# A change to a kernel

A Trainium2 kernel in raw Bass. Each change is traced through the code before it is run; then its result is given, and at the end why.

## The inputs

From the reference program:

~~~python
D_MODEL = 1024
BATCH = 1
SEQ = 256
DEPTH = 2
N_MIXERS = 2
D_FF = 4 * D_MODEL
NORM_EPS = 1e-6
GLA_HEADS = 4
GLA_DK = D_MODEL // 2 // GLA_HEADS
GLA_DV = D_MODEL // GLA_HEADS
GLA_GATE_RANK = 16
GLA_TAU = 16.0
GLA_CHUNK = 64
GLA_IN = 2 * GLA_HEADS * GLA_DK + 2 * D_MODEL + GLA_GATE_RANK
DIFF_HEADS = 8
DIFF_DH = D_MODEL // DIFF_HEADS // 2
DIFF_DV = 2 * DIFF_DH
DIFF_IN = 3 * D_MODEL
ROPE_THETA = 500000.0
ROPE_DIM = DIFF_DH // 4
Q_BLOCK = 128
N_GLA = (DEPTH + 1) // 2
N_DIFF = DEPTH // 2
EPS = 1e-6
BLOCK = 128
RET_HEADS = D_MODEL // 256
RET_DK = 256
RET_DV = 2 * RET_DK
RET_QK = RET_HEADS * RET_DK
RET_V = RET_HEADS * RET_DV
RET_IN = 2 * RET_QK + 2 * RET_V
ROPE_BASE = 10000.0
SB_HEADS = D_MODEL // 64
SB_DH = 64
SB_IN = 3 * SB_HEADS * SB_DH
D_FF_2 = 2816
CONV_W = 3
_drawn_inputs = setup_inputs
def setup_inputs(seed=0):
    out = dict(first_inputs(seed))
    for name, value in second_inputs(seed + 1).items():
        if name != "x":
            out[name + "_2"] = value
    return out
def setup_inputs(seed=0):
    import zlib
    import numpy as np
    out = dict(_drawn_inputs(seed))
    spreads = {}
    factors = {'gla_b_a': 3.28,
     'gla_b_r': 8.0,
     'gla_norm_g': 3.488,
     'diff_subln_g': 3.161,
     'sb_norm_2': 5.107,
     'ffn_norm_2': 3.095,
     'ffn_conv_b_2': 3.135,
     'final_norm_2': 2.82}
    for name, (base, spread) in spreads.items():
        noise = np.random.default_rng([zlib.crc32(name.encode()), seed]).standard_normal(out[name].shape)
        drawn = base * np.exp(spread * noise) if base else spread * noise
        out[name] = __import__('jax').numpy.asarray(drawn.astype(out[name].dtype))
    for name, factor in factors.items():
        out[name] = (out[name] * factor).astype(out[name].dtype)
    return out
~~~

## The kernel

This version passes the check below. Parts that the changes do not touch are left out, as marked.

~~~python
import math
import numpy as np
import concourse.bass as bass
from concourse import mybir
from contextlib import ExitStack
P = 128
T = 256
TT = T // P
D = 1024
KT = D // P
DEPTH = 2
F_MLP = 4 * D
EPS = 1e-6
GH_, GDK, GDV, GCH = 4, 128, 256, 64
GRANK, GTAU = 16, 16.0
# ... lines 16 to 20 left out
FT = F_FFN // P
# ... lines 22 to 24 left out
LAMBDA_INIT = 0.8 - 0.6 * math.exp(-0.3)
NEG = -2.0 ** 100
ROUND = 1.5 * 2.0 ** 23
TURN = (6.28125, 0.0019350051879882812, 3.0199159819e-07)
PI32 = 3.1415925
UNITS = F_MLP // 256
MLP_UNROLL, MLP_BODIES = 4, 3
GROUPS = FT // 2
C_GV, C_GQ, C_GK, C_GR, C_GO = 0, 4, 6, 8, 12
C_M0 = 16
C_DQ = C_M0 + 2 * UNITS
C_DK, C_DV, C_DO = C_DQ + 4, C_DQ + 8, C_DQ + 12
C_M1 = C_DQ + 16
C_RQ = C_M1 + 2 * UNITS
C_RK, C_RV, C_RG, C_RO = C_RQ + 4, C_RQ + 8, C_RQ + 16, C_RQ + 24
C_F0 = C_RQ + 32
C_SQ = C_F0 + 3 * GROUPS
C_SK, C_SV, C_SO = C_SQ + 4, C_SQ + 8, C_SQ + 12
C_F1 = C_SQ + 16
NCHUNK = C_F1 + 3 * GROUPS
SH_T, SC_T, GA_T, SH_C, SC_C, GA_C = range(6)
ADA_PARTS = 6 * DEPTH
ADA_STEPS = ADA_PARTS * KT
ADA_RING = 4
# ... lines 49 to 60 left out
S_CAUS = S_SCAN + T
S_SBM = S_CAUS + 2 * P
S_NU = S_SBM + P
S_NO = S_NU + P
S_INVF = S_NO + P
S_ONE = S_INVF + ROPE_DIM // 2
S_HALF = S_ONE + 1
NSHP = S_HALF + 8
# ... lines 69 to 76 left out
def build(nc, x_d, pos_d, stream_d, ada_d, cols_d, shp_d, retc_d, wa_d, wa2_d, br_d, gng_d, lam_d, sub_d,
# ... lines 78 to 83 left out
    with ctx:
# ... lines 85 to 99 left out
        shp = sb("shp", [P, NSHP])
# ... lines 101 to 106 left out
        lamc = sb("lamc", [P, 4])
        rope = sb("rope", [P, 2, TT, ROPE_DIM // 2])
        posi = sb("posi", [P, TT], i32)
# ... lines 110 to 112 left out
        stat = sb("stat", [P, 2, 16])
# ... lines 114 to 130 left out
        g_wa = at("g_wa", 5120, [KT * GRANK])
        g_wah = at("g_wah", 5248, [KT * GRANK], f32r)
# ... lines 133 to 163 left out
        ang = at("ang", 10752, [4, TT, 8])
# ... lines 165 to 186 left out
        ada_in = [sem(f"ada_in{i}") for i in range(ADA_RING)]
        ada_more = [sem(f"ada_more{i}") for i in range(ADA_RING)]
# ... lines 189 to 195 left out
        shp_in = sem("shp_in")
        x_in = sem("x_in")
        small_in = sem("small_in")
# ... lines 199 to 220 left out
        wah_done = sem("wah_done")
# ... lines 222 to 224 left out
        z_done = sem("z_done")
# ... lines 226 to 279 left out
        ang_done = sem("ang_done")
        rope_done = sem("rope_done")
        lam_sum = sem("lam_sum")
        lam_exp = sem("lam_exp")
# ... lines 284 to 289 left out
        (TR_N0, TR_GO, TR_N1, TR_N2, TR_DO, TR_N3, TR_N4, TR_RA, TR_RB, TR_N5, TR_N6, TR_N7) = range(12)
# ... lines 291 to 311 left out
        def ffn_chunk(c0, g, part):
            if part == 2:
                return c0 + 3 * GROUPS - 1 if g == GROUPS - 1 else ffn_chunk(c0, g + 1, 1) + 1
# ... lines 315 to 320 left out
            k = ap.shape[1]
            return ap.rearrange("p (o k) -> p o k", o=1).to_broadcast([P, n, k])
# ... lines 323 to 330 stand in the diff
                    if part:
# ... lines 332 to 337 stand in the diff
                sp.dma_start(raw[:, c, :], stream_d[c * P:(c + 1) * P, :]).then_inc(raw_in[c], 16)
            with sp.Fori(1, NCHUNK // NSLOT) as i:
                for s in range(NSLOT):
                    sp.wait_ge(lo_done[s], i)
                    sp.dma_start(raw[:, s, :], stream_d[bass.ds((i * NSLOT + s) * P, P), :]).then_inc(raw_in[s], 16)
            for c in range(NCHUNK - NCHUNK % NSLOT, NCHUNK):
                s, v = slot_visit(c)
                sp.wait_ge(lo_done[s], v)
                sp.dma_start(raw[:, s, :], stream_d[c * P:(c + 1) * P, :]).then_inc(raw_in[s], 16)
            for t in range(TT):
                sp.wait_ge(fin_done, 1 + t)
                sp.dma_start(out_d[t * P:(t + 1) * P, :], xn[:, t, :]).then_inc(out_in, 16)
            sp.wait_ge(out_in, 16 * TT)
        @block.gpsimd
        def _(pool):
            pc = Count(pool_chain)
            for dst, src in ((posi[:, :], pos_d), (lamv[:, :], lam_d), (gng[:, :], gng_d), (sub[:, :], sub_d),
                             (g_wa[:, :], wa_d), (g_w2[0:GRANK, :], wa2_d), (row[:, :], br_d)):
                pool.dma_start(dst, src).then_inc(small_in, 16)
# ... lines 357 to 364 left out
            def ada_load(s):
                pool.wait_ge(ada_step, s - ADA_RING + 1)
                pool.dma_start(ada[:, s % ADA_RING, :], ada_d[s * P:(s + 1) * P, :]).then_inc(ada_more[s % ADA_RING], 16)
            pool.wait_ge(shp_in, 16)
# ... lines 369 to 374 left out
            for s in range(2 * KT + ADA_RING, 5 * KT):
                ada_load(s)
            for h in range(GH_):
                pool.wait_ge(gsq_done, 2 * h + 2)
                inverse_rms(stat[:, 1, 2 * h:2 * h + 2], stat[:, 0, 2 * h:2 * h + 2], 2, GDV).then_inc(grs_done, 1)
            norm(1)
            with pool.Fori(0, MLP_BODIES) as i:
                for k in range(KT):
                    pool.wait_ge(ada_step, i * KT + (5 * KT + k - ADA_RING + 1))
# ... lines 384 to 395 stand in the diff
            pool.dma_start(retc[:, :], retc_d).then_inc(retc_in, 16)
            pool.wait_ge(ada_mm, ADA_PARTS)
# ... lines 398 to 401 left out
            for h in range(RH_):
                pool.wait_ge(rsq, 2 * h + 2)
                inverse_rms(stat[:, 1, 2 * h:2 * h + 2], stat[:, 0, 2 * h:2 * h + 2], 2, RDV).then_inc(rrs, 1)
# ... lines 405 to 407 left out
        def _(act):
            ac = Count(act_chain)
            def hi(c):
                if not isinstance(c, tuple) and c >= NCHUNK:
                    return
                s, v = slot_visit(c)
                act.wait_ge(raw_in[s], v * 16 + 16)
                if isinstance(c, tuple) or v:
                    act.wait_ge(used[s], v)
                act.activation(w_hi[:, s, :], raw[:, s, :], ACT.Copy).then_inc(hi_done[s], 1)
# ... lines 418 to 439 left out
            def split_stage(stage, dst):
                for b in range(4):
                    act.wait_ge(tr_done, 4 * stage + b + 1)
                    act.activation(dst[:, 2 * b:2 * b + 2, :].rearrange("p k t -> p (k t)"), ps[:, 4 + b, :],
                                   ACT.Copy).then_inc(hh_done, 1)
            def read_y(y, dst, scale=1.0, func=ACT.Copy):
# ... lines 446 to 449 left out
            def gate_row(g):
                act.wait_ge(gate_mm, g + 1)
                for j in range(2):
                    last = act.activation(row[:, j * 512:(j + 1) * 512], ps[:, 6 + j, :], ACT.Copy, scale=-1.0)
                last.then_inc(gate_done, 1)
            act.wait_ge(cols_in, 16)
# ... lines 456 to 470 stand in the diff
            hi(0)
            act.wait_ge(gsc_done, 1)
            norm_rows(TR_N0, lambda kt: gsc[:, kt:kt + 1], lambda kt: mod[:, SH_T * KT + kt:SH_T * KT + kt + 1])
            for c in range(1, NSLOT):
                hi(c)
            act.wait_ge(abs_done, 1)
            ac.inc(act.activation(g_t[:, :, :], g_t[:, :, :], ACT.Exp, scale=-1.0))
            act.wait_ge(act_chain, ac.n)
            act.activation(g_t[:, :, :], g_t[:, :, :], ACT.Ln, bias=shp[:, S_ONE:S_ONE + 1]).then_inc(ln_done, 1)
            hi(C_GV + 4)
            hi(C_GV + 5)
# ... lines 482 to 486 left out
            act.activation(g_es[:, :, :], g_t[:, :, :], ACT.Exp, scale=1.0 / GTAU).then_inc(eb_done, 1)
# ... lines 488 to 491 left out
            for b in range(2):
                act.wait_ge(kt_mm, b + 1)
                act.activation(g_kst[:, 2 * b:2 * b + 2, :, :].rearrange("p h t k -> p (h t k)"), ps[:, 6 + b, :],
                               ACT.Copy).then_inc(kst_done, 1)
# ... lines 496 to 501 left out
            for h in range(GH_):
                act.wait_ge(go_mm, h + 1)
                for t in range(TT):
                    k = 2 * h + t
                    act.activation(h_hi[:, k, :], ps[:, h, t * GDV:(t + 1) * GDV], ACT.Square,
                                   accum_out=stat[:, 0, k:k + 1]).then_inc(gsq_done, 1)
# ... lines 508 to 546 left out
            def d_features(dst, n):
                for b in range(4):
                    act.wait_ge(dtr, n + b + 1)
                    act.activation(dst[:, 2 * b:2 * b + 2, :].rearrange("p k t -> p (k t)"), ps[:, 4 + b, :],
                                   ACT.Copy).then_inc(dtr_act, 1)
            for c in range(C_DQ, C_DQ + 3):
                hi(c + 4)
            read_y(Y_DQ, d_q, DDH ** -0.5)
            for c in range(C_DQ + 3, C_DK + 3):
                hi(c + 4)
            read_y(Y_DK, d_k)
            hi(C_DK + 7)
            d_features(d_qt, 0)
            hi(C_DV + 4)
# ... lines 561 to 568 stand in the diff
                for i in range(2):
                    for t, first, n in ((1, 0, 2 * P), (0, 2 * P, P)):
                        k = 2 * i + t
                        last = act.activation(d_p[:, r, i, first:first + n], ps[:, d_bank(h) + i, first:first + n],
                                              ACT.Exp, bias=d_st[:, r, 0, k:k + 1], accum_out=d_st[:, r, 1, k:k + 1])
                last.then_inc(ds_exp, 1)
            def d_out(h):
                act.wait_ge(do_mm, h + 1)
                out = ps[:, 0, (h % 2) * T:(h % 2 + 1) * T].rearrange("p (t k) -> p t k", t=TT)
                for t in range(TT):
                    act.activation(h_lo[:, 2 * (h % 2) + t, 0:DDV], out[:, t, :], ACT.Square,
                                   accum_out=stat[:, 0, 2 * h + t:2 * h + t + 1])
# ... lines 581 to 586 stand in the diff
                    act.wait_ge(da_done, h + 1)
                    d_exp(h + 3)
            split_stage(TR_DO, h_hi)
            for c in range(C_DO, C_DO + 3):
                hi(c + 4)
            gate_row(2)
            act.wait_ge(gsc_done, 4)
            norm(3, X_DIFF, TR_N3, C_DO + 7, lambda kt: gsc[:, 3 * KT + kt:3 * KT + kt + 1],
# ... lines 595 to 597 left out
            norm(5, X_FG, TR_N4, C_RQ + 3, lambda kt: cols[:, COL_RET + kt:COL_RET + kt + 1], None)
# ... lines 599 to 611 left out
            for k in range(TT * RH_):
                act.wait_ge(ro_mm, k + 1)
                junk = (h_hi if k < 4 else h_lo)[:, 2 * (k % 4):2 * (k % 4) + 2, :].rearrange("p k t -> p (k t)")
                act.activation(junk, ps[:, k % 4, :], ACT.Square, accum_out=stat[:, 0, k:k + 1]).then_inc(rsq, 1)
# ... lines 616 to 620 left out
            def ffn(layer, c0):
                def last_tap(g, value):
                    G = GROUPS * layer + g
                    act.wait_ge(*multiplied(ffn_chunk(c0, g, value)))
                    if g >= 2:
                        act.wait_ge(hid_done, 2 * UNITS + G - 1)
# ... lines 627 to 633 left out
                for g in range(GROUPS):
                    last_tap(g, 0)
                    hi(c)
                    act.wait_ge(cg_dve, GROUPS * layer + g + 1)
# ... lines 638 to 641 left out
                    if g:
                        hi(c)
                        c += 1
            ffn(0, C_F0)
            norm(7, X_F0, TR_N6, C_SQ + 3, lambda kt: cols[:, COL_SB + kt:COL_SB + kt + 1], None)
            for n in range(2 * KT // 2):
                act.wait_ge(*multiplied(C_SQ + n))
                dst, m = (s_q, n) if n < 4 else (s_k, n - 4)
                act.activation(dst[:, 2 * m:2 * m + 2, :].rearrange("p k t -> p (k t)"), ps[:, 4 + n % 4, :], ACT.Copy,
                               scale=SDH ** -0.5 if n < 4 else 1.0).then_inc(c_act, 1)
                hi(C_SQ + n + 4)
# ... lines 653 to 659 stand in the diff
                ln = s_b[:, p % 3, 0, :, :]
                if p >= 3:
# ... lines 662 to 664 left out
                ac.inc(act.activation(ln, ln, ACT.Exp, scale=-1.0))
                act.wait_ge(act_chain, ac.n)
                act.activation(ln, ln, ACT.Ln, bias=shp[:, S_ONE:S_ONE + 1]).then_inc(sln, 1)
            def s_exp(p):
                act.wait_ge(e_mm, p + 1)
                act.activation(s_b[:, p % 3, 0, :, :], ps[:, s_bank(p):s_bank(p) + 2, 0:3 * P], ACT.Exp)\
                    .then_inc(sexp, 1)
            def s_out(p):
                act.wait_ge(so_mm, p + 1)
# ... lines 674 to 679 stand in the diff
                    s_out(p - 1)
# ... lines 681 to 683 left out
            for c in range(C_SO, C_SO + 3):
                hi(c + 4)
            norm(8, X_SB, TR_N7, C_SO + 7, lambda kt: cols[:, COL_FFN + KT + kt:COL_FFN + KT + kt + 1], None)
# ... lines 687 to 689 left out
        def _(dve):
            dc = Count(dve_chain)
            def link(instruction):
                dc.inc(instruction)
                dve.wait_ge(dve_chain, dc.n)
            def lo(c):
                if not isinstance(c, tuple) and c >= NCHUNK:
                    return
                s, v = slot_visit(c)
                dve.wait_ge(hi_done[s], v + 1)
                dve.tensor_tensor(w_lo[:, s, :], raw[:, s, :], w_hi[:, s, :].bitcast(f32), ALU.subtract)\
                    .then_inc(lo_done[s], 1)
# ... lines 702 to 711 left out
            def steps(first, n):
                for s in range(first, first + n):
                    if s % KT == 0:
                        dve.wait_ge(ada_mm, s // KT)
                    add_step(s, s % KT, s % ADA_RING, ada_more, 16 * ((s - 2 * KT) // ADA_RING + 1))
            def finish_part(p, bank):
                dve.wait_ge(ada_mm, p + 1)
                dve.tensor_tensor(mod[:, p * KT:(p + 1) * KT], ps[:, bank, 0:KT],
                                  cols[:, COL_ADAB + p * KT:COL_ADAB + (p + 1) * KT], ALU.add).then_inc(mod_done, 1)
# ... lines 721 to 744 left out
            def split_stage(stage, dst, src_hi):
                for b in range(4):
                    dve.wait_ge(hh_done, 4 * stage + b + 1)
                    dve.tensor_tensor(dst[:, 2 * b:2 * b + 2, :].rearrange("p k t -> p (k t)"), ps[:, 4 + b, :],
                                      src_hi[:, 2 * b:2 * b + 2, :].rearrange("p k t -> p (k t)").bitcast(f32),
                                      ALU.subtract).then_inc(hl_done, 1)
            def make_diag(p):
                dve.wait_ge(mod_done, p + 1)
                for kt in range(KT):
                    last = dve.tensor_scalar(diag[:, kt, :], ident, mod[:, p * KT + kt:p * KT + kt + 1], None, ALU.mult)
                last.then_inc(diag_done, 1)
            def add_gated(y, g):
                dve.wait_ge(gate_done, g + 1)
                for b in range(4):
# ... lines 759 to 762 left out
                    dve.tensor_tensor(x[:, b // 2, half], x[:, b // 2, half], xn[:, b // 2, half], ALU.add)\
# ... lines 764 to 812 stand in the diff
            for h in range(GH_):
                last = dve.tensor_scalar(g_z[:, h, :], ps[:, 6 + h // 2, (h % 2) * T:(h % 2 + 1) * T],
                                         cols[:, COL_BA + h:COL_BA + h + 1], None, ALU.add)
            last.then_inc(z_done, 1)
            dve.wait_ge(z_done, 1)
# ... lines 818 to 821 left out
            link(dve.tensor_scalar(g_z[:, :, :], g_z[:, :, :], 0.0, None, ALU.min))
# ... lines 823 to 836 left out
            steps(2 * KT + 4, 4)
            dve.wait_ge(eb_done, 1)
            dve.wait_ge(qzero, 1)
            for n in range(2):
                dve.wait_ge(*multiplied(C_GQ + n))
                for f in range(2):
# ... lines 843 to 845 left out
                    for c in range(2):
                        last = dve.scalar_tensor_tensor(g_q[:, h, :, c, c * GCH:(c + 1) * GCH], src[:, :, c, :],
# ... lines 848 to 856 stand in the diff
                dve.tensor_tensor(flat(g_ki), ps[:, 4 + n, :], flat(g_en), ALU.mult)
                dve.tensor_tensor(flat(g_ks), ps[:, 4 + n, :], flat(g_es), ALU.mult).then_inc(c_dve, 1)
# ... lines 859 to 867 stand in the diff
                                  ps[:, 4 + b, :].rearrange("p (a k) -> p a k", a=4),
                                  bcast(shp[:, S_GLAM:S_GLAM + P], 4), ALU.mult).then_inc(sm_done, 1)
            def state(h):
# ... lines 871 to 875 left out
                link(dve.tensor_copy(st[:, 0, :], kv[0]))
                link(dve.scalar_tensor_tensor(st[:, 1, :], st[:, 0, :], el[:, 4 * h + 1:4 * h + 2], kv[1],
# ... lines 878 to 889 stand in the diff
                dve.tensor_tensor(g_r[:, b // 2, half], ps[:, b, :], row[:, half], ALU.add).then_inc(y_dve, 1)
# ... lines 891 to 894 left out
            link(last)
            for h in range(GH_):
# ... lines 897 to 899 left out
                for t in range(TT):
                    last = dve.scalar_tensor_tensor(g_o[:, t, h * GDV:(h + 1) * GDV], ps[:, h, t * GDV:(t + 1) * GDV],
                                                    stat[:, 1, 2 * h + t:2 * h + t + 1],
# ... lines 903 to 917 stand in the diff
                def unit(u, par):
# ... lines 919 to 922 left out
                    dve.tensor_tensor(hid_lo[:, par, :, :].rearrange("p f t -> p (f t)"), m_sq[:, par, :],
                                      hid_hi[:, par, :, :].rearrange("p f t -> p (f t)").bitcast(f32), ALU.subtract)\
# ... lines 925 to 932 left out
                with dve.Fori(0, MLP_BODIES) as it:
                    for j in range(MLP_UNROLL):
                        unit(it * MLP_UNROLL + (B + 2 + j), j % 2)
                        for q in range(2):
                            c = c0 + 7 + 2 * j + q
                            lo((c % NSLOT, it * 2 + c // NSLOT))
                            if with_ada and j < 2:
                                for k in (4 * j + 2 * q, 4 * j + 2 * q + 1):
                                    if k == 0:
                                        dve.wait_ge(ada_mm, it + 5)
                                    add_step(it * KT + (5 * KT + k), k, k % ADA_RING, ada_more,
                                             it * 32 + 16 * ((3 * KT + k) // ADA_RING + 1))
                    if with_ada:
                        dve.wait_ge(ada_mm, it + 6)
                        dve.tensor_tensor(mod[:, bass.ds(it * KT + 5 * KT, KT)], ps[:, 6, 0:KT],
                                          cols[:, bass.ds(it * KT + (COL_ADAB + 5 * KT), KT)], ALU.add)\
                            .then_inc(mod_done, 1)
                c = c0 + 7 + 2 * MLP_UNROLL * MLP_BODIES
                make_diag(6 * layer + GA_C)
# ... lines 952 to 964 stand in the diff
                x1, x2 = v[:, :, :, 0:8], v[:, :, :, 8:16]
# ... lines 966 to 976 left out
                link(each(ALU.mult, r[3], a1, sin))
                each(ALU.subtract, a1, r[0], r[1])
                each(ALU.add, a2, r[2], r[3]).then_inc(done, 1)
                dve.wait_ge(done, 1)
            for e in range(3):
                lo(C_DQ + e + 4)
                steps(8 * KT + 2 * e, 2)
            lo(C_DQ + 7)
            steps(8 * KT + 6, 2)
            dve.wait_ge(rope_done, 1)
            dve.wait_ge(*(y_read(Y_DQ, 3)))
# ... lines 988 to 1003 stand in the diff
                m = d_st[:, r, 0, :].rearrange("p (i t) -> p i t", i=2)
                dve.tensor_reduce(m[:, :, 1], ps[:, b:b + 2, 0:2 * P], AX, ALU.max, negate=True)
                dve.tensor_reduce(m[:, :, 0], ps[:, b:b + 2, 2 * P:3 * P], AX, ALU.max, negate=True).then_inc(ds_max, 1)
            def d_combine(h):
                r, par = h % 3, h % 2
                dve.wait_ge(ds_exp, h + 1)
                link(dve.reciprocal(d_st[:, r, 2, :], d_st[:, r, 1, :]))
                link(dve.tensor_scalar(d_st[:, r, 2, 2:4], d_st[:, r, 2, 2:4], lamc[:, 0:1], None, ALU.mult))
# ... lines 1012 to 1039 left out
            for h in range(DH_):
                d_transposed(h)
                if h + 1 < DH_:
                    d_combine(h + 1)
                if h + 3 < DH_:
# ... lines 1045 to 1064 stand in the diff
            dve.wait_ge(rstd_done, 5)
            dve.wait_ge(fg_in, 16)
            for t in range(TT):
                dve.scalar_tensor_tensor(x[:, t, :], x[:, t, :], rstd[:, t:t + 1], acc[:, :], ALU.mult, ALU.mult)\
# ... lines 1069 to 1074 stand in the diff
                dst, h = (r_q, n) if n < RH_ else (r_k, n - RH_)
                dve.wait_ge(*multiplied(C_RQ + n))
# ... lines 1077 to 1080 left out
                dve.tensor_tensor(dst[:, 2 * h, :], r_t[:, 0, 0, :], r_t[:, 1, 1, :], ALU.subtract)
                dve.tensor_tensor(dst[:, 2 * h + 1, :], r_t[:, 1, 0, :], r_t[:, 0, 1, :], ALU.add)\
                    .then_inc(rqk_done, 1)
                dve.wait_ge(rqk_done, n + 1)
                lo(C_RQ + n + 4)
# ... lines 1086 to 1093 left out
            for h in range(RH_):
                dve.wait_ge(rrs, h + 1)
                for t in range(TT):
                    k = 2 * h + t
                    g = r_g[:, t, h * RDV:(h + 1) * RDV]
                    dve.scalar_tensor_tensor(g, ps[:, k % 4, :], stat[:, 1, k:k + 1], g, ALU.mult, ALU.mult)\
# ... lines 1100 to 1106 stand in the diff
                    dve.wait_ge(*y_written(y, b))
                    half = slice((b % 2) * 512, (b % 2 + 1) * 512)
                    dve.tensor_tensor(x[:, b // 2, half], x[:, b // 2, half], ps[:, b, :], ALU.add).then_inc(x_done, 1)
# ... lines 1110 to 1115 stand in the diff
                    G = GROUPS * layer + g
                    dve.wait_ge(cv_act if value else cg_act, G + 1)
                    for back in (1, 2):
                        for f in range(2):
# ... lines 1120 to 1122 left out
                            last = dve.scalar_tensor_tensor(v, src, cols[:, k:k + 1], v, ALU.mult, ALU.add)
                        if back == 1:
                            link(last)
                    last.then_inc(cv_dve if value else cg_dve, 1)
                c = c0 + 4
                for g in range(GROUPS):
                    G = GROUPS * layer + g
# ... lines 1130 to 1135 left out
                    link(dve.tensor_tensor(f_p[:, par, :, :], f_cv[:, par, 0, :, :], f_cv[:, par, 1, :, :], ALU.mult))
                    link(dve.tensor_copy(hid_hi[:, par, :, :], f_p[:, par, :, :]))
                    dve.tensor_tensor(hid_lo[:, par, :, :], f_p[:, par, :, :], hid_hi[:, par, :, :].bitcast(f32),
# ... lines 1139 to 1153 stand in the diff
                if p >= 3:
                    dve.wait_ge(e_mm, p - 2)
                dve.scalar_tensor_tensor(s_b[:, p % 3, 1, :, :], ps[:, s_bank(p):s_bank(p) + 2, 0:3 * P], 0.0,
                                         s_b[:, p % 3, 0, :, :], ALU.max, ALU.add).then_inc(spm, 1)
            def s_lo(p):
                dve.wait_ge(so_hi, p + 1)
                dve.tensor_tensor(h_lo[:, p, :], ps[:, so_bank(p), 0:T], h_hi[:, p, :].bitcast(f32), ALU.subtract)\
                    .then_inc(so_lo, 1)
            s_soft(0)
            for p in range(SH_ // 2):
                if p + 1 < SH_ // 2:
# ... lines 1165 to 1176 stand in the diff
            norm_mean(9)
            dve.wait_ge(rstd_done, 10)
# ... lines 1179 to 1183 left out
        def _(pe):
# ... lines 1185 to 1213 left out
            def h_rows(c, i, n, bank_free=None, hb=h_hi, lb=h_lo, fresh=None):
                kt = 2 * (i % 4)
                if fresh is not None:
                    pe.wait_ge(hl_done, 4 * fresh + i % 4 + 1)
                rows(c, lambda k, t: hb[:, kt + k, t * P:(t + 1) * P], lambda k, t: lb[:, kt + k, t * P:(t + 1) * P],
                     i == 0, i == n - 1, bank_free)
            def cols_chunk(c, bank, fresh=None):
                s = chunk_ready(c)
                for f in range(2):
                    out = ps[:, bank, f * T:(f + 1) * T]
                    for kt in range(KT):
                        if fresh is not None and f == 0 and kt % 2 == 0:
                            pe.wait_ge(hl_done, 4 * fresh + kt // 2 + 1)
# ... lines 1227 to 1252 left out
            def sum_part(p, bank):
                pe.wait_ge(ada_step, max(p + 1, 2) * KT)
                if p:
                    pe.wait_ge(mod_done, p)
                for j in range(KT):
                    last = pe.matmul(ps[:, bank, j:j + 1], acc[:, j * P:(j + 1) * P], shp[:, S_ONE:S_ONE + 1],
                                     start=True, stop=True)
                last.then_inc(ada_mm, 1)
            def gate(g):
                pe.wait_ge(diag_done, g + 1)
                for j in range(2):
# ... lines 1264 to 1270 stand in the diff
                pe.wait_ge(ada_in[slot], 16 * ((2 * k + 1) // ADA_RING + 1))
                for j in range(2):
# ... lines 1273 to 1279 stand in the diff
                pe.wait_ge(srow_done, j // 4 + 1)
                last = pe.matmul(ps[:, 1, j:j + 1], srow[0:1, j * P:(j + 1) * P], shp[0:1, S_ONE:S_ONE + 1],
# ... lines 1282 to 1285 left out
            for kt in range(KT):
# ... lines 1287 to 1289 left out
                pe.matmul(out, wa(g_wah, kt), h_hi[:, kt, :], start=kt == 0, stop=False)
                pe.matmul(out, wa(g_wah, kt), h_lo[:, kt, :], start=False, stop=False)
                last = pe.matmul(out, wa(g_wal, kt), h_hi[:, kt, :], start=False, stop=kt == KT - 1)
            last.then_inc(a_mm, 1)
            h_rows(C_GV, 0, 4, lambda b: (mod_done, 2))
# ... lines 1295 to 1298 left out
            last.then_inc(z_mm, 1)
            for i in range(1, 4):
# ... lines 1301 to 1315 stand in the diff
                for h in (2 * b, 2 * b + 1):
                    for t in range(TT):
# ... lines 1318 to 1354 left out
            h_rows(C_GR + 3, 3, 4)
            for h in range(GH_):
                g_output(h)
                if h + 2 < GH_:
# ... lines 1359 to 1366 stand in the diff
            h_rows(C_GO + 3, 3, 4)
            norm(1)
            def mlp(layer, c0, with_ada, stage):
                B = UNITS * layer
                def up(u, par, c, later, fresh=None):
                    if later:
                        pe.wait_ge(relu_done, u - 1)
                    cols_chunk(c, 4 + par, fresh)
# ... lines 1375 to 1415 left out
                    last.then_inc(dtr, 1)
            for i in range(4):
# ... lines 1418 to 1424 stand in the diff
            d_transposes(d_q, 0)
            h_rows(C_DV, 0, 4, lambda b: y_read(Y_DK, b))
            pe.wait_ge(dtr_act, 1)
            sum_part(9, 4)
            h_rows(C_DV + 1, 1, 4)
# ... lines 1430 to 1432 left out
            h_rows(C_DV + 2, 2, 4)
            h_rows(C_DV + 3, 3, 4)
# ... lines 1435 to 1521 left out
            def ffn(layer, c0, stage):
# ... lines 1523 to 1527 left out
                def down(g):
                    pe.wait_ge(hid_done, 2 * UNITS + B + g + 1)
# ... lines 1530 to 1594 left out
def shape_constants():
    shp = np.zeros((P, NSHP), np.float32)
# ... lines 1597 to 1600 left out
    shp[:, S_CAUS:S_CAUS + 2 * P] = np.tile(np.where(c <= r, 0.0, NEG), 2)
# ... lines 1602 to 1661 left out
def kernel(**inputs):
# ... lines 1663 to 1673 left out
    shp, retc = shape_constants()
# ... lines 1675 to 1699 left out
~~~

## The check

Each version is built for the chip and then run in the instruction-level simulator with its race detector on. The run must end, and the outputs must be finite and agree with the reference within bounds. A version can fail by a data race, a semaphore race, a deadlock, NaN or inf, wrong values, a read of memory that it has not written, or a refusal by the build. The simulator fills memory that was never written with NaN and refuses most reads of bytes that still belong to an earlier tile.

## Change 1, to the kernel above

~~~diff
--- before.py
+++ after.py
@@ -323,8 +323,6 @@
         @block.sync
         def _(sp):
             sp.dma_start(cols[:, :], cols_d).then_inc(cols_in, 16)
-            sp.dma_start(x[:, :, :], x_d).then_inc(x_in, 16)
-            sp.dma_start(shp[:, :], shp_d).then_inc(shp_in, 16)
             for s in range(2 * KT):
                 part, k = s % 2, s // 2
                 if s >= ADA_RING:
@@ -332,6 +330,10 @@
                         sp.wait_ge(ada_pe, k - 1)
                     else:
                         sp.wait_ge(ada_step, s - ADA_RING + 2)
+                if s == 2:
+                    sp.dma_start(x[:, :, :], x_d).then_inc(x_in, 16)
+                if s == 3:
+                    sp.dma_start(shp[:, :], shp_d).then_inc(shp_in, 16)
                 first = (part * KT + k) * P
                 sp.dma_start(ada[:, s % ADA_RING, :], ada_d[first:first + P, :]).then_inc(ada_in[s % ADA_RING], 16)
             for c in range(NSLOT):
@@ -384,12 +386,12 @@
                     pool.dma_start(ada[:, k % ADA_RING, :], ada_d[bass.ds((i * KT + (5 * KT + k)) * P, P), :])\
                         .then_inc(ada_more[k % ADA_RING], 16)
             norm(2)
-            for s in range(8 * KT, 11 * KT + ADA_RING):
+            for s in range(8 * KT, 10 * KT + 6 + ADA_RING):
                 ada_load(s)
             for h in range(DH_):
                 pool.wait_ge(do_act, h + 1)
                 inverse_rms(stat[:, 1, 2 * h:2 * h + 2], stat[:, 0, 2 * h:2 * h + 2], 2, DDV).then_inc(drs, 1)
-            for s in range(11 * KT + ADA_RING, ADA_STEPS):
+            for s in range(10 * KT + 6 + ADA_RING, ADA_STEPS):
                 ada_load(s)
             norm(3)
             pool.wait_ge(ada_step, ADA_STEPS)
@@ -456,15 +458,16 @@
             act.activation(csil[:, :], cols[:, COL_C:COL_C + KT], ACT.Silu).then_inc(csil_done, 1)
             act.wait_ge(x_in, 16)
             squares(0, None, xn)
-            act.wait_ge(ang_done, 1)
+            act.wait_ge(small_in, 16 * 7)
+            act.activation(g_wah[:, :], g_wa[:, :], ACT.Copy).then_inc(wah_done, 1)
+            act.wait_ge(ang_done, 2)
             act.activation(rope[:, :, :, :].rearrange("p a t k -> p (a t k)"),
                            ang[:, 2:4, :, :].rearrange("p a t k -> p (a t k)"), ACT.Sin).then_inc(rope_done, 1)
             act.preload_act_table_set("natural_log_exp_and_others")
+            act.wait_ge(lam_sum, 1)
+            act.activation(lamc[:, 2:4], lamc[:, 0:2], ACT.Exp).then_inc(lam_exp, 1)
             act.activation(maskr[:, 0:P], ident, ACT.Copy)
             act.activation(maskr[:, P:4 * P], shp[:, S_CAUS:S_CAUS + 3 * P], ACT.Copy).then_inc(mask_done, 1)
-            act.wait_ge(lam_sum, 1)
-            act.activation(lamc[:, 2:4], lamc[:, 0:2], ACT.Exp).then_inc(lam_exp, 1)
-            act.activation(g_wah[:, :], g_wa[:, :], ACT.Copy).then_inc(wah_done, 1)
             act.wait_ge(ada_pe, KT)
             for j in range(2):
                 act.activation(srow[0:1, j * 512:(j + 1) * 512], ps[0:1, 2 + j, :], ACT.Copy).then_inc(srow_done, 1)
@@ -561,8 +564,8 @@
             hi(C_DV + 5)
             d_features(d_kt, 4)
             hi(C_DV + 6)
+            act.preload_act_table_set("natural_log_exp_and_others")
             read_y(Y_DV, d_v)
-            hi(C_DV + 7)
             def d_exp(h):
                 act.wait_ge(ds_max, h + 1)
                 r = h % 3
@@ -581,6 +584,7 @@
                 act.activation(d_o[:, :, h * DDV:(h + 1) * DDV], out, ACT.Copy).then_inc(do_act, 1)
             for h in range(3):
                 d_exp(h)
+            hi(C_DV + 7)
             for h in range(DH_):
                 d_out(h)
                 if h + 3 < DH_:
@@ -653,7 +657,6 @@
             for c in range(C_SV, C_SV + 3):
                 hi(c + 4)
             read_y(Y_SV, s_v)
-            hi(C_SV + 7)
             act.preload_act_table_set("natural_log_exp_and_others")
             def s_log(p):
                 act.wait_ge(z_ready, p + 1)
@@ -674,6 +677,7 @@
                 act.activation(h_hi[:, p, :], ps[:, so_bank(p), 0:T], ACT.Copy).then_inc(so_hi, 1)
             s_log(0)
             s_log(1)
+            hi(C_SV + 7)
             for p in range(SH_ // 2):
                 s_exp(p)
                 if p >= 1:
@@ -764,49 +768,54 @@
                         .then_inc(x_done, 1)
             def early_step(k):
                 add_step(2 * k, k, 2 * k % ADA_RING, ada_in, 16 * (2 * k // ADA_RING + 1), 2)
+            def angles():
+                dve.wait_ge(small_in, 16 * 7)
+                link(dve.tensor_copy(stat[:, 0, 0:TT], posi[:, :]))
+                for t in range(TT):
+                    last = dve.tensor_scalar(ang[:, 0, t, :], shp[:, S_INVF:S_INVF + 8], stat[:, 0, t:t + 1], None,
+                                             ALU.mult)
+                link(last)
+            def reduce_angle(n, quarter):
+                turns, whole, rest = ang[:, 1, :, :], ang[:, 0, :, :], ang[:, n, :, :]
+                link(dve.tensor_scalar(turns, whole, 1.0 / (2 * math.pi), quarter, ALU.mult, ALU.add))
+                link(dve.tensor_scalar(turns, turns, ROUND, -ROUND, ALU.add, ALU.add))
+                link(dve.scalar_tensor_tensor(rest, turns, -TURN[0], whole, ALU.mult, ALU.add))
+                link(dve.scalar_tensor_tensor(rest, turns, -TURN[1], rest, ALU.mult, ALU.add))
+                link(dve.scalar_tensor_tensor(rest, turns, -TURN[2], rest, ALU.mult, ALU.add))
+                if quarter:
+                    link(dve.tensor_scalar(rest, rest, math.pi / 2, None, ALU.add))
+                dve.tensor_scalar(rest, rest, PI32, -PI32, ALU.min, ALU.max).then_inc(ang_done, 1)
             dve.wait_ge(csil_done, 1)
             early_step(0)
+            early_step(1)
+            dve.wait_ge(shp_in, 16)
             norm_mean(0)
-            early_step(1)
+            early_step(2)
             norm_diag(0, False)
-            early_step(2)
             early_step(3)
+            angles()
             early_step(4)
-            dve.wait_ge(small_in, 16 * 7)
-            dve.wait_ge(shp_in, 16)
-            pf = stat[:, 0, 0:TT]
-            link(dve.tensor_copy(pf, posi[:, :]))
-            for t in range(TT):
-                last = dve.tensor_scalar(ang[:, 0, t, :], shp[:, S_INVF:S_INVF + 8], stat[:, 0, t:t + 1], None, ALU.mult)
-            link(last)
-            for n, quarter in ((2, 0.25), (3, 0.0)):
-                link(dve.tensor_scalar(ang[:, 1, :, :], ang[:, 0, :, :], 1.0 / (2 * math.pi), quarter, ALU.mult, ALU.add))
-                link(dve.tensor_scalar(ang[:, 1, :, :], ang[:, 1, :, :], ROUND, -ROUND, ALU.add, ALU.add))
-                link(dve.scalar_tensor_tensor(ang[:, n, :, :], ang[:, 1, :, :], -TURN[0], ang[:, 0, :, :], ALU.mult, ALU.add))
-                link(dve.scalar_tensor_tensor(ang[:, n, :, :], ang[:, 1, :, :], -TURN[1], ang[:, n, :, :], ALU.mult, ALU.add))
-                link(dve.scalar_tensor_tensor(ang[:, n, :, :], ang[:, 1, :, :], -TURN[2], ang[:, n, :, :], ALU.mult, ALU.add))
-                if quarter:
-                    link(dve.tensor_scalar(ang[:, n, :, :], ang[:, n, :, :], math.pi / 2, None, ALU.add))
-            dve.tensor_scalar(ang[:, 2:4, :, :].rearrange("p a t k -> p (a t k)"),
-                              ang[:, 2:4, :, :].rearrange("p a t k -> p (a t k)"), PI32, -PI32, ALU.min, ALU.max)\
-                .then_inc(ang_done, 1)
+            reduce_angle(2, 0.25)
+            early_step(5)
+            reduce_angle(3, 0.0)
+            early_step(6)
             lv = lamv[:, :].rearrange("p (a b k) -> p a b k", a=2, b=2)
             link(dve.tensor_tensor(lamp[:, :, :], lv[:, :, 0, :], lv[:, :, 1, :], ALU.mult))
             dve.tensor_reduce(lamc[:, 0:2], lamp[:, :, :], AX, ALU.add).then_inc(lam_sum, 1)
             dve.tensor_scalar(sub[:, :], sub[:, :], 1.0 - LAMBDA_INIT, None, ALU.mult)
-            dve.wait_ge(lam_exp, 1)
-            link(dve.tensor_tensor(lamc[:, 0:1], lamc[:, 3:4], lamc[:, 2:3], ALU.subtract))
-            link(dve.tensor_scalar(lamc[:, 0:1], lamc[:, 0:1], -LAMBDA_INIT, None, ALU.add))
+            early_step(7)
             dve.wait_ge(wah_done, 1)
             dve.tensor_tensor(g_wal[:, :], g_wa[:, :], g_wah[:, :].bitcast(f32), ALU.subtract).then_inc(wal_done, 1)
-            for k in range(5, KT):
-                early_step(k)
             finish_part(0, 0)
             finish_part(1, 1)
             norm_scale(0, SC_T)
             norm_split(TR_N0)
             for c in range(NSLOT):
                 lo(c)
+            dve.wait_ge(lam_exp, 1)
+            link(dve.tensor_tensor(lamc[:, 0:1], lamc[:, 3:4], lamc[:, 2:3], ALU.subtract))
+            dve.tensor_scalar(lamc[:, 0:1], lamc[:, 0:1], -LAMBDA_INIT, None, ALU.add)
+            dve.wait_ge(rope_done, 1)
             dve.wait_ge(a_mm, 1)
             dve.tensor_copy(g_a[0:GRANK, :], ps[0:GRANK, 4, 0:T]).then_inc(a_done, 1)
             dve.wait_ge(z_mm, 1)
@@ -848,9 +857,9 @@
                                                         GDK ** -0.5, dec[:, :, c, :], ALU.mult, ALU.mult)
                 last.then_inc(c_dve, 1)
                 lo(C_GQ + n + 4)
-                steps(3 * KT + 2 * n, 2)
-                if n == 0:
+                if n:
                     finish_part(2, 6)
+                    steps(3 * KT, 4)
             for n in range(2):
                 dve.wait_ge(*multiplied(C_GK + n))
                 flat = lambda a: a[:, 2 * n:2 * n + 2, :].rearrange("p h t -> p (h t)")
@@ -859,9 +868,9 @@
                 lo(C_GK + n + 4)
                 steps(3 * KT + 4 + 2 * n, 2)
             lo(C_GR + 4)
+            lo(C_GR + 5)
             finish_part(3, 6)
             steps(4 * KT, 2)
-            lo(C_GR + 5)
             for b in range(2):
                 dve.wait_ge(sc_mm, b + 1)
                 dve.tensor_tensor(g_sm[:, 2 * b:2 * b + 2, :, :].rearrange("p h t k -> p (h t) k"),
@@ -878,12 +887,10 @@
                                               ALU.mult, ALU.add))
                 dve.scalar_tensor_tensor(st[:, 2, :], st[:, 1, :], el[:, 4 * h + 2:4 * h + 3], kv[2],
                                          ALU.mult, ALU.add).then_inc(st_done, 1)
-            steps(4 * KT + 2, 3)
             lo(C_GR + 6)
+            steps(4 * KT + 2, 2)
             state(0)
             state(1)
-            steps(4 * KT + 5, 3)
-            lo(C_GR + 7)
             for b in range(4):
                 dve.wait_ge(*y_written(Y_GR, b))
                 half = slice((b % 2) * 512, (b % 2 + 1) * 512)
@@ -903,15 +910,17 @@
                                                     g_r[:, t, h * GDV:(h + 1) * GDV], ALU.mult, ALU.mult)
                 last.then_inc(o_done, 1)
             split_stage(TR_GO, h_lo, h_hi)
+            lo(C_GR + 7)
+            steps(4 * KT + 4, 4)
+            make_diag(GA_T)
             lo(C_GO + 4)
-            make_diag(GA_T)
             finish_part(4, 4)
             norm_scale(1, SC_C)
-            for c in range(C_GO + 1, C_GO + 3):
-                lo(c + 4)
+            lo(C_GO + 5)
             add_gated(Y_GOUT, 0)
             norm_diag(1)
             norm_split(TR_N1)
+            lo(C_GO + 6)
             lo(C_GO + 7)
             def mlp(layer, c0, with_ada):
                 B = UNITS * layer
@@ -952,13 +961,15 @@
                 for i in range(2 + MLP_UNROLL * MLP_BODIES, UNITS):
                     unit(B + i, i % 2)
                     lo(c)
-                    lo(c + 1)
+                    if i < UNITS - 1:
+                        lo(c + 1)
                     c += 2
             mlp(0, C_M0, True)
             norm_scale(2, 6 + SC_T)
             add_gated(Y_M0, 1)
             norm_diag(2)
             norm_split(TR_N2)
+            lo(C_DQ + 2)
             lo(C_DQ + 3)
             def rotate(q, done):
                 v = q[:, :, :].rearrange("p t (g k) -> p t g k", k=DDH)
@@ -988,16 +999,20 @@
             rotate(d_q, rope_q)
             for e in range(4):
                 lo(C_DK + e + 4)
-                if e == 0:
+                if e == 1:
                     finish_part(8, 4)
-                steps(9 * KT + 2 * e, 2)
+                    steps(9 * KT, 4)
+                if e > 1:
+                    steps(9 * KT + 2 * e, 2)
             dve.wait_ge(*(y_read(Y_DK, 3)))
             rotate(d_k, rope_k)
             for e in range(4):
-                lo(C_DV + e + 4)
+                if e < 3:
+                    lo(C_DV + e + 4)
                 if e == 0:
                     finish_part(9, 4)
-                steps(10 * KT + 2 * e, 2)
+                if e < 2:
+                    steps(10 * KT + 3 * e, 3)
             def d_maxima(h):
                 dve.wait_ge(ds_mm, h + 1)
                 b, r = d_bank(h), h % 3
@@ -1045,20 +1060,24 @@
                     d_maxima(h + 3)
                 if h >= 1:
                     d_scale(h - 1)
+                if h == 2:
+                    lo(C_DV + 7)
+                if h == 4:
+                    steps(10 * KT + 6, 2)
             make_diag(6 + GA_T)
             d_scale(DH_ - 1)
             split_stage(TR_DO, h_lo, h_hi)
             lo(C_DO + 4)
             finish_part(10, 4)
             norm_scale(3, 6 + SC_C)
-            steps(11 * KT, 3)
-            for e in range(1, 3):
-                lo(C_DO + e + 4)
-                steps(11 * KT + 3 * e, 3 if e == 1 else 2)
+            steps(11 * KT, 4)
+            lo(C_DO + 5)
             add_gated(Y_DOUT, 2)
             norm_diag(3)
             norm_split(TR_N3)
+            lo(C_DO + 6)
             lo(C_DO + 7)
+            steps(11 * KT + 4, 4)
             mlp(1, C_M1, False)
             add_gated(Y_M1, 3)
             norm_mean(4)
@@ -1069,6 +1088,7 @@
                     .then_inc(x_done, 1)
             norm_diag(5)
             norm_split(TR_N4)
+            lo(C_RQ + 2)
             lo(C_RQ + 3)
             dve.wait_ge(retc_in, 16)
             for n in range(2 * RH_):
@@ -1100,7 +1120,7 @@
                         .then_inc(ry, 1)
             split_stage(TR_RA, h_lo, h_hi)
             split_stage(TR_RB, y_lo, y_hi)
-            for c in range(C_RO, C_RO + 7):
+            for c in range(C_RO, C_RO + 6):
                 lo(c + 4)
             def add_plain(y):
                 for b in range(4):
@@ -1110,6 +1130,7 @@
             add_plain(Y_ROUT)
             norm_diag(6)
             norm_split(TR_N5)
+            lo(C_RO + 10)
             lo(C_RO + 11)
             def ffn(layer, c0):
                 def earlier_taps(g, value):
@@ -1139,15 +1160,16 @@
                                       ALU.subtract).then_inc(hid_done, 1)
                     lo(c + 1)
                     c += 2
-                    if g:
+                    if 0 < g < GROUPS - 1:
                         lo(c)
                         c += 1
             ffn(0, C_F0)
             add_plain(Y_F0)
             norm_diag(7)
             norm_split(TR_N6)
+            lo(C_SQ + 2)
             lo(C_SQ + 3)
-            for c in range(C_SQ, C_SQ + 12):
+            for c in range(C_SQ, C_SQ + 11):
                 lo(c + 4)
             def s_soft(p):
                 dve.wait_ge(sln, p + 1)
@@ -1165,12 +1187,15 @@
                     s_soft(p + 1)
                 if p >= 1:
                     s_lo(p - 1)
+                if p == 1:
+                    lo(C_SV + 7)
             s_lo(SH_ // 2 - 1)
-            for c in range(C_SO, C_SO + 3):
+            for c in range(C_SO, C_SO + 2):
                 lo(c + 4)
             add_plain(Y_SOUT)
             norm_diag(8)
             norm_split(TR_N7)
+            lo(C_SO + 6)
             lo(C_SO + 7)
             ffn(1, C_F1)
             add_plain(Y_F1)
@@ -1264,7 +1289,6 @@
                     last = pe.matmul(ps[:, 6 + j, :], shp[:, S_NO:S_NO + P],
                                      diag[:, 4 * j:4 * j + 4, :].rearrange("p k n -> p (k n)"), start=True, stop=True)
                 last.then_inc(gate_mm, 1)
-            pe.wait_ge(shp_in, 16)
             pe.wait_ge(csil_done, 1)
             for k in range(KT):
                 slot = (2 * k + 1) % ADA_RING
@@ -1273,7 +1297,8 @@
                     last = pe.matmul(ps[0:1, 2 + j, :], csil[:, k:k + 1], ada[:, slot, j * 512:(j + 1) * 512],
                                      start=k == 0, stop=k == KT - 1)
                 last.then_inc(ada_pe, 1)
-                if k == 1:
+                if k == 2:
+                    pe.wait_ge(shp_in, 16)
                     norm(0)
             sum_part(0, 0)
             for j in range(KT):
@@ -1301,15 +1326,14 @@
                 h_rows(C_GV + i, i, 4)
             for n in range(2):
                 cols_chunk(C_GQ + n, 4 + n)
-                if n == 0:
-                    pe.wait_ge(z_done, 1)
-                    sum_part(2, 6)
+            pe.wait_ge(z_done, 1)
+            sum_part(2, 6)
             for n in range(2):
                 pe.wait_ge(c_dve, n + 1)
                 cols_chunk(C_GK + n, 4 + n)
             h_rows(C_GR, 0, 4, lambda b: y_read(Y_GV, b))
+            h_rows(C_GR + 1, 1, 4)
             sum_part(3, 6)
-            h_rows(C_GR + 1, 1, 4)
             pe.wait_ge(c_dve, 4)
             pe.wait_ge(mod_done, 4)
             for b in range(2):
@@ -1359,8 +1383,8 @@
                     chunk_states(h + 2)
             transposes(TR_GO, g_o, lambda b: (o_done, b + 1))
             h_rows(C_GO, 0, 4, fresh=TR_GO)
+            h_rows(C_GO + 1, 1, 4, fresh=TR_GO)
             sum_part(4, 4)
-            h_rows(C_GO + 1, 1, 4, fresh=TR_GO)
             h_rows(C_GO + 2, 2, 4, fresh=TR_GO)
             pe.wait_ge(hl_done, 4 * (TR_GO + 1))
             gate(0)
@@ -1418,7 +1442,7 @@
                 h_rows(C_DQ + i, i, 4, fresh=TR_N2)
             for i in range(4):
                 h_rows(C_DK + i, i, 4, lambda b: y_read(Y_DQ, b))
-                if i == 0:
+                if i == 1:
                     sum_part(8, 4)
             pe.wait_ge(rope_q, 1)
             pe.wait_ge(mod_done, 9)
~~~

### Trace

1. Hunks in order.
- sp: `x` and `shp` loads move into the ring loop at s=2 and s=3 (x_in, shp_in).
- pool: the ada load split moves from 11*KT+4 to 10*KT+6+4.
- act start: g_wah copy moves up, `ang_done` target becomes 2, lam Exp moves before the masks.
- act later: hi(C_DV+7) moves behind d_exp, hi(C_SV+7) behind s_log(1), and one table preload is added.
- dve start: early steps are interleaved with `angles` and `reduce_angle`, the lam tail moves after `lo`, and a rope_done wait is added.
- dve body: `lo`, `steps`, `make_diag` and `finish_part` are reordered in GLA, MLP tail, DIFF, RET, FFN and SB.
- pe: shp_in wait and norm(0) move to k==2; sum_part 2, 3, 4 and 8 are each moved later.

2. Is `shp` read before it lands? PE waits for it at `if k == 2: pe.wait_ge(shp_in, 16)`, ahead of norm(0), and sum_part, which reads it, follows that. DVE has `dve.wait_ge(shp_in, 16)` before norm_mean(0); early steps 0 and 1 sit ahead of it, and add_step's body is not printed, but its printed arguments are ring slots. Act reads `ident` for maskr only after `ang_done` 2, which DVE reaches past its own shp_in wait. Pool keeps its wait. Those waits cover every printed reader.

3. Does the start-up ring lock? sp takes s=4 at ada_step>=2 (early_step(0)), s=5 at ada_pe>=1, s=7 at ada_pe>=2, s=9 at ada_pe>=3. PE has ada_pe=3 before it blocks in norm(0). DVE reaches norm_diag(0) after early_step(2), which needs s=4 only. PE then resumes. early_step(6) is s=12: sp passes s=11 at ada_pe>=4 and s=12 at ada_step>=10, that is, early_step(4). Act blocks on lam_sum behind early_step(6), with nothing ahead of it that PE's printed lines need. The masks come later than before; norm(0)'s body is left out, but `norm_diag` prepares a diagonal for it, and no printed line ties norm(0) to mask_done.

4. Angles. `reduce_angle(2, 0.25)` ends on an unlinked clamp of ang[2]; `reduce_angle(3, 0.0)` writes ang[1] and ang[3], disjoint from that. Each other dependent pair is linked, which the Trainium skill requires, since it says the VectorE drain does not protect a same-engine read after write. Act waits for `ang_done` 2, so both clamps are finished. The clamp keeps the order min then max.

5. g_wah: act waits `small_in` 16*7, the full count of all seven pool loads, so g_wa has landed. DVE still waits wah_done before g_wal. lam: lamc[:,0:1] is rewritten after lam_exp, with the first instruction linked; its last write is far ahead of d_combine, with many later links between. The rope_done wait stands before g_a is written. norm_split and `lo` now run before lam_exp, writing h_lo and w_lo; the placements of these are left out.

6. GLA, part 2. DVE at n=1 waits ada_mm>=3. PE runs GQ 0 and 1, then sum_part(2,6), needing z_done and ada_step>=24; steps 16..23 precede the GQ loop. Then steps 24..27, then 28..31 in GK, giving 32 for sum_part(3). Bank 6 is released by mod_done 3, which sum_part(3) itself waits for.

7. `lo(C_GR + 5)`, chunk 13, now precedes finish_part(3,6). PE runs GR, GR+1, sum_part(3), so slot 13's previous use ends first. PE then waits mod_done 4 before its GLA attention. Could act's hi(13) sit behind kst, which needs kt_mm? Then DVE would wait on hi(13), act on PE, PE on mod_done. Act lines 482 to 501 are partly left out, so this cannot be decided from print; no printed line shows that order.

8. Pool loads up to s=39 before the GLA rms loop; s=39 waits ada_step>=36. DVE now does 32..33 and 34..35 before `state`, total exactly 36. The remaining 36..39 come after TR_GO, needing no further load. sum_part(4) waits 40; DVE runs those steps before finish_part(4,4), and lo(15) before them needs only GR+3. Bank 4 of TR_GO is read out by hl_done before PE's GO rows begin. This count closes with no slack.

9. GO and MLP tail. lo 16, 17, then 18 and 19 after norm_split(TR_N1); add_gated needs only GO 0..3, already converted. In the MLP tail c begins at c0+31: i=14 does 31, 32; i=15 does 33 and skips 34. 34 is C_DQ+2 (or C_RQ+2), and both are added. No chunk is missing or doubled.

10. DIFF. DK: e=1 does finish_part(8) and 72..75, then 76..77, 78..79. PE's sum_part(8) at i==1 needs 72, already done; act's hi(C_DK+5) is in a printed loop before read_y(Y_DK). DV: 80..82, 83..85, total 86. Pool's last early load is s=89, waiting 86. At h==4 steps 86, 87 are already loaded. sum_part(10) needs 88; its PE line is left out. finish_part(10,4) reads bank 4 after TR_DO has used that bank, so the sum must follow TR_DO, past h==4.

11. hi(C_DV+7) waits the use of DV+3, done before scores; DVE takes lo at h==2, and act passes hi before d_out(0), so neither waits on the other. Bank or slot sharing is unchanged.

12. Part 11. steps(88,4) reach 92; pool's s=95 waits 92, so norm(3) on pool is not blocked. Then 92..95 follow norm_split(TR_N3). Would sum_part(11) stand before PE's norm(3)? No finish_part(11) is printed before mlp(1), so its bank would have to survive the norm; that line is unprinted. No lock is shown.

13. RET: lo up to C_RO+9, then 10, 11. FFN: 2+3(G-1) chunks from c0+4 end at c0+3G+2, C_SQ+2; the skipped last one is added back for layer 0 and lies beyond NCHUNK for layer 1. SB: lo up to C_SQ+14, and C_SV+7 (15) at p==1; act's hi precedes s_exp(0). SO: 4, 5, then 6, 7. All are covered once, in slot order.

14. Weighing: every printed count closes, two of them exactly (36 and 92). The riskiest changed access is act's Sin read of ang, closed by `act.wait_ge(ang_done, 2)`. The leftover risk is a deadlock through an unprinted act or PE order at chunk 13. The forecast is a pass.

Verdict before the run: it passes the check (chance of passing: 80 in 100).

### Result

The version passed the check.

## Why change 1 passed

A near version deadlocked:

~~~text
DeadlockException: Deadlock detected!
simulate(): machine quiescent with 12 timeline(s) still parked — deadlock:
  Core 0: DVE waits for PL, PL waits for DVE.
  The program has branches, so an instruction said to be still to come may never run.
  Core 0: DVE is stuck at I-2836 (TensorScalarPtr, kernel.py:1048): drs (Sem199) is 0 and must be >= 1. PL I-439 (TensorTensor, kernel.py:362) would add 1, but comes 3 instructions after I-433, where PL is stuck; 7 more instructions would add to it.
[cut]
~~~

From that version to this one:

~~~diff
--- before.py
+++ after.py
@@ -387,10 +387,10 @@
                         .then_inc(ada_more[k % ADA_RING], 16)
             norm(2)
-            for s in range(8 * KT, 11 * KT + ADA_RING):
+            for s in range(8 * KT, 10 * KT + 6 + ADA_RING):
                 ada_load(s)
             for h in range(DH_):
                 pool.wait_ge(do_act, h + 1)
                 inverse_rms(stat[:, 1, 2 * h:2 * h + 2], stat[:, 0, 2 * h:2 * h + 2], 2, DDV).then_inc(drs, 1)
-            for s in range(11 * KT + ADA_RING, ADA_STEPS):
+            for s in range(10 * KT + 6 + ADA_RING, ADA_STEPS):
                 ada_load(s)
             norm(3)
~~~

The easiest break is the circle between the Pool queue and the vector queue in the differential attention. Pool issues its early loads before it computes any `drs`, and `ada_load(s)` first waits `ada_step` for s - 3.

DVE now does only `steps(10 * KT + 3 * e, 3)` for e = 0 and 1, steps 80 to 85, before the head loop. `ada_step` is then 86. Steps 86 and 87 come at `if h == 4:`, after `d_scale(0)` at h = 1, which by its place and the message needs `drs` 1; its body is left out.

The bound `10 * KT + 6 + ADA_RING` makes the last early load s = 89, which waits for exactly 86. Steps 86 and 87 find their rows already loaded. Later s = 95 waits for 92, which `steps(11 * KT, 4)` reaches before `norm_split(TR_N3)`.

The near version kept `11 * KT + ADA_RING`, so s = 90 waits for 87. The message has DVE waiting for `drs` 1 and PL stuck at I-433, before I-439 would add it; that I-433 is the wait of s = 90 is likely, the message being cut. The starting kernel had that bound safely, since four pairs of steps brought `ada_step` to 88, what s = 91 asks for.

The rule, that an in-order queue must not wait for a step its peer takes only after the queue's own later result, comes from the code and message.

On a chip. No chip run of this version is shown, and a pass in the simulator leaves that open.

The trace in hindsight. The forecast was right. Step 10 decided it: it counted 86 and found that s = 89 waits for 86, but never named the `drs` wait of `d_scale(0)`, which turns a larger bound into a deadlock. Step 14 is false in "two of them exactly (36 and 92)": 86 closes exactly too, so there are at least three. Its choice of the Sin read as the riskiest place missed this cycle. Step 3 is too strong in "nothing ahead of it that PE's printed lines need": the `srow` copies stand behind the `lam_sum` wait and PE waits `srow_done` for them, which is harmless because `lam_sum` needs only `ada_pe` 4 from PE. Step 11 is too strong in "neither waits on the other": `lo(C_DV + 7)` waits `hi_done` from act, and what holds is that no circle closes.

Step 7 left chunk 13 open on unprinted lines, and step 12 left the bank of sum_part(11) open; the pass shows no deadlock or wrong value from either in the simulator. Step 10's claim that the part-10 sum follows TR_DO, and step 3's reading of norm(0), rest on left-out lines.

To carry over. When steps that free a load ring move past a wait on the loading queue's own later result, recount the last load issued before that result: the step count it waits for must be reached before the peer blocks.
